# A change to a kernel

A Trainium2 kernel in raw Bass. Each change is traced through the code before it is run; then its result is given, and at the end why.

## The inputs

From the reference program:

~~~python
D_MODEL = 1024
BATCH = 1
SEQ = 512
DEPTH = 1
HGRN_KDIM = 128
HGRN_VDIM = 128
HGRN_HEADS = D_MODEL // HGRN_KDIM
HGRN_WIDTH = HGRN_HEADS * HGRN_KDIM
GLA_CHUNK = 64
SG_CHUNK = 128
SG_GROUP_CH = 128
SG_GROUPS = D_MODEL // SG_GROUP_CH
SG_WIDTH = SG_GROUPS * SG_GROUP_CH
IN_SPLITS = (HGRN_WIDTH, HGRN_WIDTH, HGRN_WIDTH, HGRN_WIDTH, HGRN_WIDTH,
             SG_WIDTH, SG_WIDTH, SG_WIDTH, D_MODEL, D_MODEL)
IN_WIDTH = 5 * HGRN_WIDTH + 3 * SG_WIDTH + 2 * D_MODEL
RMS_EPS = 1e-6
LN_EPS = 1e-5
LB_FLOOR = 1e-20
CHUNK = 64
MIX_WIDTH = D_MODEL
POOL_WIDTH = MIX_WIDTH // 2
POOL_WINDOWS = (2, 4, 8, 16)
POOL_GROUP = POOL_WIDTH // len(POOL_WINDOWS)
ATTN_HEADS = 8
HEAD_DIM = (MIX_WIDTH - POOL_WIDTH) // ATTN_HEADS
ATTN_WIDTH = ATTN_HEADS * HEAD_DIM
IDX_HEADS = 8
IDX_DIM = 64
TOPK_MAX = 256
Q_BLOCK = 128
ROPE_THETA = 10000.0
MEM_TOKENS = 256
MEM_HEADS = 4
MEM_HEAD_DIM = 128
MEM_WIDTH = MEM_HEADS * MEM_HEAD_DIM
N_GROUPS = 4
EXPERTS_PER_GROUP = 8
def setup_inputs(seed=0):
    out = dict(first_inputs(seed))
    for name, value in second_inputs(seed + 1).items():
        if name != "x":
            out[name + "_2"] = value
    return out
def setup_inputs(seed=0):
    import zlib
    import numpy as np
    out = dict(_drawn_inputs(seed))
    spreads = {}
    factors = {'ln_b': 3.783,
     'q_norm_2': 5.612,
     'k_norm_2': 4.76,
     'idx_k_norm_2': 3.475,
     'xattn_norm_2': 5.247,
     'mem_norm_2': 4.311,
     'xattn_q_norm_2': 5.267,
     'xattn_k_norm_2': 7.776,
     'router_group_b_2': 19.16,
     'router_expert_b_2': 35.247,
     'ffn_norm_2': 8.0}
    for name, (base, spread) in spreads.items():
        noise = np.random.default_rng([zlib.crc32(name.encode()), seed]).standard_normal(out[name].shape)
        drawn = base * np.exp(spread * noise) if base else spread * noise
        out[name] = __import__('jax').numpy.asarray(drawn.astype(out[name].dtype))
    for name, factor in factors.items():
        out[name] = (out[name] * factor).astype(out[name].dtype)
    return out
~~~

## The kernel

This version passes the check below. Parts that the changes do not touch are left out, as marked.

~~~python
from contextlib import ExitStack
import numpy as np
import concourse.bass as bass
from concourse import mybir
ALU = mybir.AluOpType
ACT = mybir.ActivationFunctionType
AX_X = mybir.AxisListType.X
F32 = mybir.dt.float32
I32 = mybir.dt.int32
P = 128
T = 512
D = 1024
KT = D // P
NB = T // P
# ... lines 15 to 23 left out
MEM = 256
FF = 256
EXPERTS = 32
EPG = 8
CAP = 64
PAIRS = EXPERTS // 2
SLOT_ROUNDS = T // CAP
# ... lines 31 to 65 left out
def slot_value(unit):
    kind, n = unit
    if kind == "p":
        return 16 * (n // QKV + 1)
    if kind == "v":
        return 16 * (n // 4 + 1)
    slot, before = UG_SLOT[unit]
# ... lines 73 to 78 stand in the diff
    def __call__(self, ins):
        ins.then_inc(self.sem, 1)
        self.n += 1
# ... lines 82 to 86 left out
def flat(ap):
    return ap.rearrange("p a c -> p (a c)")
class Core:
    def __init__(self, nc, ctx, dram):
        self.nc, self.ctx, self.dram = nc, ctx, dram
        self.names = 0
        self.scope, self.held = ExitStack(), []
# ... lines 94 to 101 stand in the diff
        self.held.append(handle)
        return handle
    def recycle(self):
        runs = []
        for n in sorted(h.num for h in self.held):
            if runs and runs[-1][1] == n:
                runs[-1][1] = n + 1
            else:
                runs.append([n, n + 1])
        with self.nc.Block() as block:
            @block.gpsimd
            def _(pool):
                for a, b in runs:
                    pool.sem_clear(range(a, b))
        self.scope.close()
        self.scope, self.held = ExitStack(), []
    def slot(self, j):
        return self.W[:, j, :].rearrange("p (k c) -> p k c", c=P)
    def first_tiles(self, name, slots, kt=KT):
        def issue(sp, free):
            for i, j in enumerate(slots):
                free(j)
                sp.dma_start(self.W[:, j, 0:kt * P], self.dram[name][i]).then_inc(self.w_in[j], 16)
        return issue
    def first_group(self, name, n):
        def issue(sp, free):
            for j in range(n):
                free(j)
                sp.dma_start(self.W[:, j, :], self.dram[name][0:1, :, j, :].rearrange("h p c -> p (h c)"))\
                    .then_inc(self.w_in[j], 16)
        return issue
    def whole(self, name, base, n, c):
        def issue(sp, free):
            free(base + n - 1)
# ... lines 136 to 172 stand in the diff
    nc, dram = core.nc, core.dram
    core.ones = ctx.enter_context(nc.sbuf_tensor("ones", [P, P], F32))
    core.ident = ctx.enter_context(nc.sbuf_tensor("ident", [P, P], F32))
    core.cols = ctx.enter_context(nc.sbuf_tensor("cols", [P, NCOLS], F32))
    core.eps = ctx.enter_context(nc.sbuf_tensor("eps", [P, 3], F32))
    core.spare = ctx.enter_context(nc.sbuf_tensor("spare", [P, 4], F32))
    core.xT = ctx.enter_context(nc.sbuf_tensor("xT", [P, KT, T], F32))
    core.hT = ctx.enter_context(nc.sbuf_tensor("hT", [P, KT, T], F32))
    loaded = core.sem("constants_loaded")
    with nc.Block() as block:
        @block.sync
        def _(sp):
            sp.dma_start(core.xT[:], dram["xT"][:]).then_inc(loaded, 16)
# ... lines 186 to 195 left out
def col(core, name, k=0):
    c = COLS[name] + k
    return core.cols[:, c:c + 1]
def rms_norm(core, src, dst, kt, n, weight, ahead=()):
    nc = core.nc
    sq_ready, sum_ready, rs_ready = core.sem("sq_ready"), core.sem("sum_ready"), core.sem("rs_ready")
    with (nc.sbuf_tensor(f"sq{core.names}", [P, kt, n], F32) as sq,
          nc.sbuf_tensor(f"rs{core.names}", [P, n], F32) as rs,
          nc.psum_tensor(f"sum{core.names}", [P, 512], F32) as total, nc.Block() as block):
# ... lines 205 to 209 left out
        def _(act):
            nc.scalar.preload_act_table_set(LN_EXP)
            for k in range(kt):
                nc.scalar.activation(sq[:, k], src[:, k], ACT.Square).then_inc(sq_ready, 1)
# ... lines 214 to 217 left out
            nc.scalar.activation(rs[:], rs[:], ACT.Exp, scale=-0.5).then_inc(rs_ready, 1)
# ... lines 219 to 230 left out
def gla_stage(core, yaT, vg, uT, gT):
    nc, dram, hT = core.nc, core.dram, core.hT
    F_, B_, Q_, G_, V_ = range(QKV)
    scale = float(P) ** -0.5
    with ExitStack() as ctx:
        def sb(name, shape, dt=F32):
            return ctx.enter_context(nc.sbuf_tensor("gla_" + name, shape, dt))
        def ps(name, shape):
            return ctx.enter_context(nc.psum_tensor("gla_" + name, shape, F32))
# ... lines 240 to 254 left out
        S = sb("states", [P, 6, P])
        ed = sb("edge_decay", [P, 2, NB])
        sq = sb("sq", [P, T])
        rs = sq
# ... lines 259 to 269 left out
        proj_done, evac = core.sem("proj_done"), core.sem("evacuated")
# ... lines 271 to 279 left out
        w0 = list(core.w_n)
        with nc.Block() as block:
# ... lines 282 to 535 left out
            def operands(dve, i, chain, previous, exponents_next, sums_next):
# ... lines 537 to 551 left out
                def level_log(l):
                    half = P >> (l + 1)
# ... lines 554 to 562 left out
                def level_scale(l):
                    half = P >> (l + 1)
# ... lines 565 to 675 left out
def blend_stage(core, yaT, vg, uT, gT, mT, xr, ahead=()):
    nc, dram, hT = core.nc, core.dram, core.hT
    with ExitStack() as ctx:
        def sb(name, shape):
            return ctx.enter_context(nc.sbuf_tensor("bl_" + name, shape, F32))
# ... lines 681 to 692 left out
        w0 = list(core.w_n)
        TILES = 4 * KT
        FIRST_MIX = 6
        with nc.Block() as block:
# ... lines 697 to 709 left out
            def merge_tile(pe, m):
# ... lines 711 to 717 left out
                src = hT if m % 2 == 0 else yaT if m < 2 * KT else uT
# ... lines 719 to 803 left out
def residual_stage(core, name, kt, src, x_from=None):
    nc, dram = core.nc, core.dram
    w = dram[name]
    J = 4
    with nc.psum_tensor(name + "_p", [P, J, 512], F32) as pp, nc.Block() as block:
        done, added = [core.sem("proj") for _ in range(J)], core.sem("added")
        w0 = list(core.w_n)
# ... lines 811 to 836 left out
def residual_norm_stage(core, name, src, weight, x_from=None, first=None, rs1=None, scale=None, mem=None, before=(),
                        ahead=()):
    nc, dram, xT = core.nc, core.dram, core.xT
    w = dram[name]
    J = 4
    with ExitStack() as ctx:
        def sb(n, shape):
            return ctx.enter_context(nc.sbuf_tensor(f"rn_{n}{core.names}", shape, F32))
        def ps(n, shape):
            return ctx.enter_context(nc.psum_tensor(f"rn_p_{n}{core.names}", shape, F32))
        sq, acc, accw, rs = sb("sq", [P, 2, T]), sb("acc", [P, T]), sb("acc_w", [P, T]), sb("rs", [P, T])
# ... lines 848 to 856 left out
        w0 = list(core.w_n)
# ... lines 858 to 966 left out
def mid_stage(core, bias, v2, y2, y2T, qkT, u, ahead=()):
    nc, dram, hT = core.nc, core.dram, core.hT
# ... lines 969 to 971 left out
    with ExitStack() as ctx:
        def sb(n, shape):
            return ctx.enter_context(nc.sbuf_tensor("mid_" + n, shape, F32))
        def ps(n, shape):
            return ctx.enter_context(nc.psum_tensor("mid_p_" + n, shape, F32))
# ... lines 977 to 980 left out
        zk, sq, rs, tmp = sb("zk", [P, T]), sb("sq", [P, 2, T]), sb("rs", [P, 4, T]), sb("tmp", [P, T])
        rel, acc, best = sb("rel", [P, 3, T]), [sb(f"acc_{b}", [P, (b + 1) * P]) for b in (1, 2, 3)], sb("best", [P, 3, 8])
        pw, pp, pss, pr = ps("proj", [P, 2, 512]), ps("score", [P, 3, 512]), ps("sum", [P, 512]), ps("rot", [P, 2, 512])
        aux, proj_done, proj_out, sq_done, ss_done, rs_done, zn_done, dup_done, rot_done, rot_used, out_done = (
# ... lines 985 to 988 left out
        w0 = list(core.w_n)
# ... lines 990 to 993 left out
        filled = [16, 16, 16, 16, 32, *[16] * 8, *[48] * NB, 32, 32]
# ... lines 995 to 1206 left out
    for j, n in enumerate((48, 16, 16, 16, 32, 32, *[16] * 6)):
        core.w_n[j] += n
def cross_stage(core, qT, kT, v, oT, ahead=()):
    nc, hT = core.nc, core.hT
    H, MB = 4, MEM // P
    scale = float(P) ** -0.5
    with ExitStack() as ctx:
        def sb(n, shape):
# ... lines 1215 to 1221 stand in the diff
        q_done, sq_done, ss_done, rs_done, zn_done, s_done, nm_done, p_done, n_done, t_done, t_out, o_done, y_out, dch, ach = (
            core.sem("cr_" + n) for n in ("q", "squares", "sums", "rs", "q_normed", "scores", "negmax", "probs", "normed",
                                          "turned", "turned_out", "o_done", "y_out", "dve_chain", "act_chain"))
        w0 = list(core.w_n)
        with nc.Block() as block:
# ... lines 1227 to 1231 left out
            def _(pe):
                def project(h, half):
                    if half == 0:
                        pe.wait_ge(core.w_in[h], w0[h] + 16)
# ... lines 1236 to 1242 left out
                def sums(h):
# ... lines 1244 to 1246 left out
                    nc.tensor.matmul(pss[:], core.ones[:], sq[:, h % 2], start=True, stop=True).then_inc(ss_done, 1)
# ... lines 1248 to 1254 left out
                def turn(h):
                    pe.wait_ge(n_done, h + 1)
                    for c in range(MB):
                        if h:
                            pe.wait_ge(t_out, MB * (h - 1) + c + 1)
                        for b in range(NB):
                            last = nc.tensor.transpose(pT[:, c, b * P:(b + 1) * P], pr[:, h % 2, b, c * P:(c + 1) * P],
                                                       core.ident[:])
                        last.then_inc(t_done, 1)
# ... lines 1264 to 1296 left out
            def _(act):
                chain = Chain(act, ach)
                def query(h):
# ... lines 1300 to 1303 left out
                    nc.scalar.activation(sq[:, h % 2], pq[:, h % 2, :], ACT.Square).then_inc(sq_done, 1)
                def inverse(h):
# ... lines 1306 to 1309 left out
                    nc.scalar.activation(rs[:, h % 2], rs[:, h % 2], ACT.Exp, scale=-0.5).then_inc(rs_done, 1)
# ... lines 1311 to 1379 left out
def sparse_attention_stage(core, qkT, v, bias, yT, first, u, y2, memT, kmT, vm, ahead=()):
    nc, dram, hT = core.nc, core.dram, core.hT
# ... lines 1382 to 1385 left out
    with ExitStack() as ctx:
        def sb(n, shape):
            return ctx.enter_context(nc.sbuf_tensor("sa_" + n, shape, F32))
# ... lines 1389 to 1396 left out
        sq, rs = y2[:, 0:2], y2[:, 2:4]
# ... lines 1398 to 1406 left out
        w0 = list(core.w_n)
        wv = core.wide(4, 4, T)
        with nc.Block() as block:
# ... lines 1410 to 1418 left out
            def _(pe):
# ... lines 1420 to 1429 left out
                def turn(i):
                    t, b = units[i]
                    pe.wait_ge(n_done, i + 1)
                    for hh in range(2):
                        x = 2 * i + hh
                        if x >= RINGT:
                            pe.wait_ge(t_out, x - RINGT + 1)
                        for c in range(b + 1):
                            last = nc.tensor.transpose(pT[:, x % RINGT, c * P:(c + 1) * P],
                                                       pr[:, i % RINGP, hh, c * P:(c + 1) * P], core.ident[:])
                        last.then_inc(t_done, 1)
# ... lines 1441 to 1671 left out
def moe_front_stage(core, omT, x_rows, gate, most, ix, ixg, hg, hg_in):
    nc, dram, xT = core.nc, core.dram, core.xT
    G = EXPERTS // EPG
    XK = 4
    UNITS_N = SLOT_ROUNDS * EXPERTS
    h_rows = core.hT[:].rearrange("p k t -> p (k t)").rearrange("p (n d) -> p n d", d=D)
    with ExitStack() as ctx:
        def sb(n, shape, dt=F32):
            return ctx.enter_context(nc.sbuf_tensor("mf_" + n, shape, dt))
        def ps(n, shape):
# ... lines 1682 to 1695 stand in the diff
        pC = pt[:, 256:256 + EXPERTS]
        ptl = pt[:, 0:NB * 36].rearrange("p (n c) -> p n c", c=36)
        pRn = pR[:, 0:NB * EXPERTS].rearrange("p (n e) -> p n e", e=EXPERTS)
        aux, wr_in, wr_ready, proj_done, added = (core.sem(n) for n in ("aux", "router_loaded", "router_scaled", "xo_done", "x_added"))
        turned, rows_out, sq_out, ss_ready, rs_ready = (core.sem(n) for n in (
            "x_turned", "x_rows_out", "squares", "squares_summed", "rs"))
# ... lines 1702 to 1706 left out
        w0 = list(core.w_n)
        with nc.Block() as block:
            @block.sync
            def _(sp):
                sp.dma_start(wr[:], dram["w_router"].rearrange("p (k c) -> p k c", c=36)).then_inc(wr_in, 16)
                for j in range(4, KT):
                    sp.dma_start(core.W[:, j, 0:XK * P], dram["w_xo"][j]).then_inc(core.w_in[j], 16)
                sp.dma_start(br[:], dram["router_b"][0:1].partition_broadcast(P)).then_inc(aux, 16)
                sp.dma_start(desc[:], dram["moe_table"][:, 0:32]).then_inc(aux, 16)
# ... lines 1716 to 1732 stand in the diff
                    pe.wait_ge(core.w_in[i], w0[i] + 16)
                    if i >= 2:
                        pe.wait_ge(added, i - 1)
                    for k in range(XK):
                        last = nc.tensor.matmul(pp[:, i % 2, :], core.slot(i)[:, k, :], omT[:, k, :], start=(k == 0),
                                                stop=(k == XK - 1))
                    last.then_inc(proj_done, 1)
                def follow(i):
# ... lines 1741 to 1743 left out
                    for n in range(NB):
                        last = nc.tensor.transpose(pX[:, i % 2, n * P:(n + 1) * P], xT[:, i, n * P:(n + 1) * P],
# ... lines 1746 to 1782 left out
            def _(act):
# ... lines 1784 to 1803 left out
                nc.scalar.activation(rs[:], s1[:], ACT.Ln, bias=core.eps[:, 0:1], scale=1.0 / D).then_inc(rs_ready, 1)
                act.wait_ge(rs_ready, 1)
                nc.scalar.activation(rs[:], rs[:], ACT.Exp, scale=-0.5).then_inc(rs_ready, 1)
                act.wait_ge(rs_ready, 2)
                for n in range(NB):
                    nc.scalar.activation(h_rows[:, n], x_rows[:, n], ACT.Copy, scale=rs[:, n:n + 1]).then_inc(h_scaled, 1)
# ... lines 1810 to 1824 left out
            def _(dve):
# ... lines 1826 to 1843 left out
                for i in range(KT):
                    dve.wait_ge(proj_done, i + 1)
                    nc.vector.tensor_tensor(xT[:, i], xT[:, i], pp[:, i % 2, :], ALU.add).then_inc(added, 1)
# ... lines 1847 to 1849 left out
                nc.vector.tensor_reduce(s1[:], ss[:], AX_X, ALU.add).then_inc(ss_ready, 1)
# ... lines 1851 to 1896 left out
                nc.vector.tensor_scalar(ixg[:, 0:PAIRS], ix[:, 0:PAIRS], 1, None, ALU.arith_shift_right).then_inc(ix_ready, 1)
# ... lines 1898 to 1915 left out
def experts_stage(core, most, ix, ixg, hg, hg_in):
    nc, dram = core.nc, core.dram
    with ExitStack() as ctx:
        def sb(n, shape, dt=F32):
            return ctx.enter_context(nc.sbuf_tensor("ex_" + n, shape, dt))
        ixc = sb("ix", [P, 7], I32)
        hgT = sb("rowsT", [P, KT, P])
        sa, hid, hidT = sb("silu", [P, 2, FF]), sb("hidden", [P, 2, FF]), sb("hiddenT", [P, 2, FF])
        ys = sb("y", [P, 2, D])
        preset = sb("preset", [P, 16])
        pG = ctx.enter_context(nc.psum_tensor("ex_p_gu", [P, 2, 512], F32))
        pT = ctx.enter_context(nc.psum_tensor("ex_p_T", [P, 2, 512], F32))
        pH = ctx.enter_context(nc.psum_tensor("ex_p_H", [P, 512], F32))
        pY = ctx.enter_context(nc.psum_tensor("ex_p_Y", [P, 2, 512], F32))
        y_out, y_free = [core.sem("y_stored"), core.sem("y_stored")], core.sem("y_free")
# ... lines 1931 to 1965 stand in the diff
                        run(r)
            @block.gpsimd
            def _(pool):
                def column(src, u):
                    return src[:, u:u + 1] if isinstance(u, int) else src[:, bass.ds(u, 1)]
                def gather(u, e):
                    pool.wait_ge(t_done, u + 1)
                    chain(nc.gpsimd.tensor_copy(ixc[:, e:e + 1], column(ixg, u)))
                    nc.gpsimd.indirect_dma_start(
                        out=hg[:, e, :], out_offset=None, in_=core.h_rows[:],
                        in_offset=bass.IndirectOffsetOnAxis(ap=ixc[:, e:e + 1], axis=0),
                        bounds_check=T - 1, oob_is_err=False).then_inc(hg_in[e], 16)
                def scatter(u, e):
                    own = ixc[:, 2 + e:3 + e]
                    chain(nc.gpsimd.tensor_copy(own, column(ix, u)))
                    pool.wait_ge(ya, u + 2)
                    nc.gpsimd.tensor_tensor(ixc[:, 4:5], own, own, ALU.add)
                    pool.wait_ge(yb, u + 2)
                    nc.gpsimd.tensor_tensor(ixc[:, 5:6], own, own, ALU.add)
                    nc.gpsimd.indirect_dma_start(
                        out=core.Y[:], out_offset=bass.IndirectOffsetOnAxis(ap=ixc[:, 2 + e:3 + e], axis=0),
                        in_=ys[:, e, :], in_offset=None, bounds_check=2 * T - 1, oob_is_err=False).then_inc(y_out[e], 16)
                def y_is_out(e, value):
                    pool.wait_ge(y_out[e], value)
                    nc.gpsimd.tensor_tensor(ixc[:, 6:7], ixc[:, 2 + e:3 + e], ixc[:, 2 + e:3 + e], ALU.add).then_inc(y_free, 1)
                def run(r):
# ... lines 1992 to 1994 left out
                    scatter(first, 0)
# ... lines 1996 to 1998 left out
                    with pool.Fori(0, n // 2 - 1) as i:
                        u = pool.snap(i * 2 + (first + 1))
                        out = pool.snap(i * 16 + 16 * (h + 1))
                        gather(u + 3, 0)
                        scatter(u, 1)
                        y_is_out(0, out)
                        gather(u + 4, 1)
                        scatter(u + 1, 0)
# ... lines 2007 to 2014 stand in the diff
                gather(1, 1)
                gather(2, 0)
                chain.restart()
                run(0)
                pool.wait_ge(y_out[1], 16 * (PAIRS // 2))
                for e in range(2):
                    pool.wait_ge(hg_in[e], 16 * (PAIRS // 2 + 2 - e))
                with pool.If(pool.value_load(most[0:1, 0:1], min_val=0, max_val=T) > CAP):
                    with pool.Fori(1, SLOT_ROUNDS) as r:
                        run(r)
                    pool.wait_ge(y_out[1], 16 * (SLOT_ROUNDS * PAIRS // 2))
                    for e in range(2):
                        pool.wait_ge(hg_in[e], 16 * (SLOT_ROUNDS * PAIRS // 2 + 2 - e))
            @block.tensor
            def _(pe):
                def turn(u, e, seq):
                    pe.wait_ge(hg_in[e], seq)
                    pe.wait_ge(ta_out, u + 1)
                    pe.wait_ge(tb_out, u + 1)
                    for k in range(KT):
# ... lines 2035 to 2050 stand in the diff
                    pe.wait_ge(hid_done, u + 3)
                    pe.wait_ge(hT_done, u + 1)
                    for f in range(FF // P):
# ... lines 2054 to 2061 stand in the diff
                    for half in range(2):
                        for f in range(FF // P):
# ... lines 2064 to 2107 stand in the diff
                    with pe.Fori(1, SLOT_ROUNDS) as r:
                        run(r)
            @block.scalar
            def _(act):
                def silu(u, e):
                    act.wait_ge(gu_done, u + 1)
                    act.wait_ge(hid_done, u + 1)
                    nc.scalar.activation(sa[:, e], pG[:, e, 0:FF], ACT.Silu).then_inc(silu_done, 1)
                def copy_y(u, e):
                    act.wait_ge(d_done, u + 1)
                    act.wait_ge(y_free, u + 1)
# ... lines 2119 to 2137 left out
            def _(dve):
                chain = Chain(dve, dch)
                def copy_rows(u):
                    dve.wait_ge(t_done, u + 3)
                    if not (isinstance(u, int) and u == 0):
                        dve.wait_ge(gu_done, u)
                    for a, out in enumerate((ta_out, tb_out)):
                        ffn = core.cols[:, COLS["ffn"] + 4 * a:COLS["ffn"] + 4 * a + 4]
                        nc.vector.tensor_tensor(hgT[:, 4 * a:4 * a + 4, :], pT[:, a, :].rearrange("p (k c) -> p k c", c=P),
                                                ffn.unsqueeze(2).to_broadcast([P, 4, P]), ALU.mult).then_inc(out, 1)
                def hidden(u, e):
# ... lines 2149 to 2151 left out
                    nc.vector.tensor_tensor(hid[:, e], sa[:, e], pG[:, e, FF:2 * FF], ALU.mult).then_inc(hid_done, 1)
                def copy_hidden(u, e):
                    dve.wait_ge(th_done, u + 1)
                    nc.vector.tensor_copy(hidT[:, e], pH[:, 0:FF]).then_inc(hT_done, 1)
                def copy_y(u, e):
                    dve.wait_ge(d_done, u + 1)
                    dve.wait_ge(y_free, u + 1)
                    nc.vector.tensor_copy(ys[:, e, 512:1024], pY[:, 1, :]).then_inc(yb, 1)
                def run(r):
                    first, n = r * PAIRS, PAIRS
                    hidden(first, 0)
                    copy_rows(first + 1)
                    copy_hidden(first, 0)
                    with dve.Fori(0, n // 2 - 1) as i:
                        u = dve.snap(i * 2 + (first + 1))
                        hidden(u, 1)
                        copy_rows(u + 1)
                        copy_y(u - 1, 0)
                        copy_hidden(u, 1)
                        hidden(u + 1, 0)
                        copy_rows(u + 2)
                        copy_y(u, 1)
# ... lines 2174 to 2183 stand in the diff
                copy_rows(0)
                run(0)
                with dve.If(dve.value_load(most[0:1, 0:1], min_val=0, max_val=T) > CAP):
                    with dve.Fori(1, SLOT_ROUNDS) as r:
                        run(r)
def combine_stage(core, x_rows, gate, out):
    nc = core.nc
    rows = core.Y.rearrange("(n p c) d -> n p c d", p=P, c=2)
    g = core.W2[:, 0:2 * NB, :].rearrange("p (n c) d -> p n c d", c=2)
    with nc.Block() as block:
# ... lines 2194 to 2196 left out
        def _(sp):
            for n in range(NB):
                sp.dma_start(g[:, n], rows[n]).then_inc(got[n], 16)
# ... lines 2200 to 2212 left out
def build(nc, dram, out):
    with ExitStack() as ctx:
        core = Core(nc, ctx, dram)
        load_constants(core, ctx)
        rs1 = ctx.enter_context(nc.sbuf_tensor("rs_final", [P, T], F32))
        core.W3 = ctx.enter_context(nc.sbuf_tensor("weight_slots_3", [P, 4, KT * P], F32))
        room3 = core.W3[:].rearrange("p s c -> p (s c)")
        yaT = room3.rearrange("p (k t) -> p k t", t=T)
        kmT = room3[:, 0:4 * MEM].rearrange("p (h m) -> p h m", m=MEM)
        vm = room3[:, 4 * MEM:4 * MEM + 2 * T].rearrange("p (m d) -> p m d", d=T)
        memT = room3[:, 4 * T:8 * T].rearrange("p (k m) -> p k m", m=MEM)
        omT = room3[:, 4 * T:8 * T].rearrange("p (h t) -> p h t", t=T)
        with ExitStack() as first:
            vg = first.enter_context(nc.sbuf_tensor("v_rows", [P, NB, D], F32))
            gT = core.W[:, 0:4, :].rearrange("p s c -> p (s c)").rearrange("p (g t) -> p g t", t=T)
            def opening(sp, free):
                sp.dma_start(core.wide(5, 4, 512), dram["w_v"][0]).then_inc(core.w_in[5], 16)
                for n in range(3):
                    sp.dma_start(core.W[:, 9 + n, :], dram["w_u"][n]).then_inc(core.w_in[9 + n], 16)
# ... lines 2232 to 2242 left out
        with ExitStack() as mix:
            def sb(name, shape):
                return mix.enter_context(nc.sbuf_tensor(name, shape, F32))
# ... lines 2246 to 2251 left out
            mid_stage(core, bias, v2, y2, y2T, qkT, pool_u, [
                core.first_tiles("w_pool_in", range(4, 8)), core.first_tiles("w_xk", range(8, 12))])
            core.recycle()
            sparse_attention_stage(core, qkT, v2, bias, y2T, 4, pool_u, y2, memT, kmT, vm, [
                core.first_tiles("w_out2", range(4))])
            core.recycle()
            residual_norm_stage(core, "w_out2", y2T, "xattn", rs1=rs1[:], scale="final",
                                ahead=[core.first_tiles("w_xq", range(4))])
        with ExitStack() as moe:
            def sb(name, shape, dt=F32):
                return moe.enter_context(nc.sbuf_tensor(name, shape, dt))
# ... lines 2263 to 2278 stand in the diff
def _tiles(w):
    k, c = w.shape
    return np.ascontiguousarray(w.reshape(k // P, P, c // P, P).transpose(2, 1, 0, 3)).reshape(c // P, P, k)
def _rows(w):
    return np.ascontiguousarray(w.reshape(w.shape[0] // P, P, w.shape[1]).transpose(1, 0, 2))
def layout(inputs):
    a = {k: np.asarray(v) for k, v in inputs.items()}
    arr = {"xT": _rows(np.ascontiguousarray(a["x"][0].T))}
# ... lines 2287 to 2310 left out
    gw, uw, dw = (a[f"expert_w_{n}_2"][0] for n in ("gate", "up", "down"))
    gu = np.concatenate([gw.reshape(EXPERTS, KT, P, FF), uw.reshape(EXPERTS, KT, P, FF)], 3)
# ... lines 2313 to 2315 left out
    arr["w_xo"] = _tiles(a["xattn_wo_2"][0])
# ... lines 2317 to 2327 left out
def shape_constants():
# ... lines 2329 to 2332 left out
    for l in range(LEVELS):
        half = P >> (l + 1)
        masks[:, l] = ((s[:, None] // (2 * half)) == (s[None] // (2 * half))) & ((s[:, None] // half) != (s[None] // half))
    masks[:, LEVELS] = np.eye(P)
    half = 32
# ... lines 2338 to 2362 left out
def kernel(**inputs):
# ... lines 2364 to 2367 left out
    dram = {k[3:]: nc.dram_tensor(k, v.shape, mybir.dt.from_np(v.dtype), kind="ExternalInput").ap()
# ... lines 2369 to 2373 left out
~~~

## The check

Each version is built for the chip and then run in the instruction-level simulator with its race detector on. The run must end, and the outputs must be finite and agree with the reference within bounds. A version can fail by a data race, a semaphore race, a deadlock, NaN or inf, wrong values, a read of memory that it has not written, or a refusal by the build. The simulator fills memory that was never written with NaN and refuses most reads of bytes that still belong to an earlier tile.

## Change 1, to the kernel above

~~~diff
--- before.py
+++ after.py
@@ -73,6 +73,12 @@
     if slot == 5:
         return 16 * (3 if before[0] == "v" else 4)
     return 16 if before is None or before[0] == "v" else 16 + slot_value(before)
+PLACES = 10
+PARTS = [("g", 0, 0), ("g", 0, 1)]
+for _u in range(1, PAIRS):
+    PARTS += [("g", _u, 0), ("g", _u, 1), ("d", _u - 1, 0)]
+PARTS.append(("d", PAIRS - 1, 0))
+PART_AT = {part: n for n, part in enumerate(PARTS)}
 class Chain:
     def __init__(self, eng, sem):
         self.eng, self.sem, self.n = eng, sem, 0
@@ -94,8 +100,7 @@
         self.W = ctx.enter_context(nc.sbuf_tensor("weight_slots", [P, SLOTS, KT * P], F32))
         self.w_in = [ctx.enter_context(nc.semaphore(f"weight_slot_{j}")) for j in range(SLOTS)]
         self.w_n = [0] * SLOTS
-        self.gu_in = [[ctx.enter_context(nc.semaphore(f"gate_up_in_{e}{h}")) for h in range(2)] for e in range(3)]
-        self.dn_in = [ctx.enter_context(nc.semaphore(f"down_in_{e}")) for e in range(3)]
+        self.place_in = [ctx.enter_context(nc.semaphore(f"place_in_{i}")) for i in range(PLACES)]
     def sem(self, name):
         self.names += 1
         handle = self.scope.enter_context(self.nc.semaphore(f"{name}_{self.names}"))
@@ -136,37 +141,32 @@
             sp.dma_start(self.wide(base, n, c), self.dram[name].rearrange("p (k c) -> p k c", c=c))\
                 .then_inc(self.w_in[base], 16)
         return issue
-    def place_gu(self, e, h):
-        if e == 2:
-            return (self.xT, self.hT)[h][:].rearrange("p k t -> p (k t)").rearrange("p (s c) -> p s c", c=KT * P)
-        return (self.W2, self.W)[e][:, 4 * h:4 * h + 4, :]
-    def place_dn(self, e):
-        return self.W3[:] if e == 2 else (self.W2, self.W)[e][:, 8:12, :]
-    def pair_gu(self, e, h):
-        return self.place_gu(e, h).rearrange("p s c -> p (s c)").rearrange("p (x k c) -> p x k c", x=2, c=2 * FF)
-    def pair_dn(self, e):
-        return self.place_dn(e).rearrange("p s c -> p (s c)").rearrange("p (x f c) -> p x f c", x=2, c=D)
-    def load_pair_gu_half(self, sp, e, h, gu_src):
-        sp.dma_start(self.place_gu(e, h), gu_src[h]).then_inc(self.gu_in[e][h], 16)
-    def load_pair_gu(self, sp, e, gu_src):
-        for h in range(2):
-            self.load_pair_gu_half(sp, e, h, gu_src)
-    def load_pair_dn(self, sp, e, dn_src):
-        sp.dma_start(self.place_dn(e), dn_src).then_inc(self.dn_in[e], 16)
-    def pair_weights(self, x):
-        def flat_src(ap):
-            return ap.rearrange("x p c -> p (x c)").rearrange("p (s c) -> p s c", c=KT * P)
-        return [flat_src(self.dram["w_gu"][bass.ds(x, 1), :, h, :]) for h in range(2)], \
-            flat_src(self.dram["w_dn"][bass.ds(x, 1)])
-    def first_pair(self, sp, free):
-        gu_src, dn_src = self.pair_weights(0)
-        self.load_pair_gu(sp, 0, gu_src)
-        self.load_pair_dn(sp, 0, dn_src)
-    def first_pairs(self, sp, free):
-        for e in range(2):
-            gu_src, dn_src = self.pair_weights(e)
-            self.load_pair_gu(sp, e, gu_src)
-            self.load_pair_dn(sp, e, dn_src)
+    def place(self, i):
+        def quarters(t):
+            return t[:].rearrange("p k t -> p (k t)").rearrange("p (s c) -> p s c", c=KT * P)
+        if i < 6:
+            j = (0, 4, 8, 8, 0, 4)[i]
+            return (self.W2 if i < 3 else self.W)[:, j:j + 4, :]
+        return (self.W3[:], quarters(self.xT), quarters(self.hT), self.W4[:])[i - 6]
+    def as_gate_up(self, i):
+        return self.place(i).rearrange("p s c -> p (s c)").rearrange("p (x k c) -> p x k c", x=2, c=2 * FF)
+    def as_down(self, i):
+        return self.place(i).rearrange("p s c -> p (s c)").rearrange("p (x f c) -> p x f c", x=2, c=D)
+    def load_gate_up(self, sp, i, pair, h):
+        src = self.dram["w_gu"][bass.ds(pair, 1), :, h, :].rearrange("x p c -> p (x c)").rearrange("p (s c) -> p s c", c=KT * P)
+        sp.dma_start(self.place(i), src).then_inc(self.place_in[i], 16)
+    def load_down(self, sp, i, pair):
+        src = self.dram["w_dn"][bass.ds(pair, 1)].rearrange("x p c -> p (x c)").rearrange("p (s c) -> p s c", c=KT * P)
+        sp.dma_start(self.place(i), src).then_inc(self.place_in[i], 16)
+    def load_part(self, sp, c):
+        kind, u, h = PARTS[c]
+        if kind == "g":
+            self.load_gate_up(sp, c % PLACES, u, h)
+        else:
+            self.load_down(sp, c % PLACES, u)
+    def first_parts(self, sp, free):
+        for c in range(4):
+            self.load_part(sp, c)
     def wide(self, j, n, c):
         return self.W[:, j:j + n, :].rearrange("p s c -> p (s c)").rearrange("p (k c) -> p k c", c=c)
 def load_constants(core, ctx):
@@ -1215,7 +1215,7 @@
             return ctx.enter_context(nc.sbuf_tensor("cr_" + n, shape, F32))
         def ps(n, shape):
             return ctx.enter_context(nc.psum_tensor("cr_p_" + n, shape, F32))
-        sq, rs = sb("sq", [P, 2, T]), sb("rs", [P, 2, T])
+        sq, rs = (core.W4[:, n, :].rearrange("p (i t) -> p i t", t=T) for n in range(2))
         pr, prT = sb("probs", [P, 2, NB, MEM]), sb("probsT", [P, 2, MB, T])
         mx, nm, sm, rc = (sb(n, [P, H, NB]) for n in ("max", "negmax", "sum", "rec"))
         pq, pss, pS, pT, pO = ps("q", [P, 2, 512]), ps("sum", [P, 512]), ps("S", [P, NB, MEM]), ps("T", [P, MB, 512]), ps("O", [P, 512])
@@ -1682,14 +1682,15 @@
             return ctx.enter_context(nc.psum_tensor("mf_p_" + n, shape, F32))
         wr, br, desc, ids = sb("router", [P, KT, 36]), sb("bias", [P, 36]), sb("desc", [P, 32]), sb("ids", [P, 2 * NB])
         before, iota = sb("before", [P, P]), sb("iota", [P, UNITS_N])
-        sq, ss, s1, rs = sb("sq", [P, NB, 512]), sb("ss", [P, NB, 3]), sb("ss_all", [P, NB]), sb("rs", [P, NB])
+        sq = flat(core.W4[:, 0:2, :]).rearrange("p (n c) -> p n c", c=512)
+        ss, s1, rs = sb("ss", [P, NB, 3]), sb("ss_all", [P, NB]), sb("rs", [P, NB])
         zT, logits = sb("zT", [36, T]), sb("logits", [P, NB, 36])
         gx, gk, go = sb("gx", [P, NB, G]), sb("gk", [P, NB, G]), sb("go", [P, NB, G])
         em, ek, A = (sb(n, [P, NB, EXPERTS]) for n in ("em", "ek", "A"))
         Ac, O, OR = sb("A_before", [P, NB + 1, EXPERTS]), sb("chosen", [P, 2, NB, EXPERTS]), sb("ranks", [P, 2, NB, EXPERTS])
         m = sb("m", [P, 8, NB])
         at, rank, rnd, slot, unit = (sb(n, [P, 2 * NB]) for n in ("at", "rank", "round", "slot", "unit"))
-        at_slot, at_unit = sb("at_slot", [P, 2 * NB, CAP]), flat(sq).rearrange("p (j e) -> p j e", e=UNITS_N)
+        at_slot, at_unit = sb("at_slot", [P, 2 * NB, CAP]), flat(core.W4[:, 0:2, :]).rearrange("p (j e) -> p j e", e=UNITS_N)
         unit_id, slot_id = sb("unit_id", [P, 2 * NB, EXPERTS]), sb("slot_id", [P, 2 * NB, CAP])
         pp, pX, pz = ps("out", [P, 2, 512]), ps("rows", [P, 2, 512]), ps("router", [P, 512])
         pt, pR, pL = ps("logits", [P, 512]), ps("before", [P, 512]), ps("list", [P, 512])
@@ -1716,17 +1717,15 @@
                 sp.dma_start(ids[:], dram["moe_table"][:, 64:64 + 2 * NB]).then_inc(aux, 16)
                 sp.dma_start(before[:], dram["before"][:]).then_inc(aux, 16)
                 sp.dma_start(iota[:], dram["moe_iota"][:]).then_inc(aux, 16)
-                gu_src, dn_src = core.pair_weights(1)
-                gu_src2, dn_src2 = core.pair_weights(2)
-                core.load_pair_dn(sp, 1, dn_src)
-                for h in range(2):
-                    sp.wait_ge(proj_done, 4 * (h + 1))
-                    core.load_pair_gu_half(sp, 1, h, gu_src)
-                core.load_pair_dn(sp, 2, dn_src2)
+                sp.wait_ge(proj_done, 4)
+                core.load_part(sp, 4)
+                sp.wait_ge(proj_done, KT)
+                core.load_part(sp, 5)
+                core.load_part(sp, 6)
                 sp.wait_ge(z_done, 1)
-                core.load_pair_gu_half(sp, 2, 0, gu_src2)
+                core.load_part(sp, 7)
                 sp.wait_ge(h_stored, 16 * NB)
-                core.load_pair_gu_half(sp, 2, 1, gu_src2)
+                core.load_part(sp, 8)
             @block.tensor
             def _(pe):
                 def project(i):
@@ -1931,35 +1930,37 @@
         ix_ready, t_done, ta_out, tb_out, gu_done, silu_done, hid_done, th_done, hT_done, d_done, ya, yb = (
             core.sem(n) for n in ("ix_ready", "rows_turned", "turned_a", "turned_b", "gate_up", "silu", "hidden",
                                   "hidden_turned", "hiddenT", "down", "y_a", "y_b"))
-        gw, dw = core.gu_in, core.dn_in
-        gu = [[core.pair_gu(e, h) for h in range(2)] for e in range(3)]
-        dn = [core.pair_dn(e) for e in range(3)]
-        fills = [len(range(e, PAIRS, 3)) for e in range(3)]
+        place_in = core.place_in
+        fills = [len(range(i, len(PARTS), PLACES)) for i in range(PLACES)]
+        gu_at, dn_at = ((0, 1), (2, 3)), (4, 5)
         dch, ach = core.sem("dve_chain"), core.sem("act_chain")
         with nc.Block() as block:
             @block.sync
             def _(sp):
                 def first_round():
-                    for u in range(PAIRS):
-                        if u + 3 < PAIRS:
-                            gu_src, dn_src = core.pair_weights(u + 3)
-                            sp.wait_ge(gu_done, u + 1)
-                            core.load_pair_gu(sp, u % 3, gu_src)
-                            sp.wait_ge(d_done, u + 1)
-                            core.load_pair_dn(sp, u % 3, dn_src)
+                    core.load_part(sp, PLACES - 1)
+                    for c in range(PLACES, len(PARTS)):
+                        kind, u, h = PARTS[c - PLACES]
+                        sp.wait_ge(gu_done if kind == "g" else d_done, u + 1)
+                        core.load_part(sp, c)
+                def load_pair(e, pair):
+                    for h in range(2):
+                        core.load_gate_up(sp, gu_at[e][h], pair, h)
+                    return pair
                 def run(r):
                     first, n = r * PAIRS, PAIRS
                     sp.wait_ge(gu_done, first)
                     sp.wait_ge(d_done, first)
-                    core.first_pairs(sp, None)
+                    for e in range(2):
+                        load_pair(e, e)
+                        core.load_down(sp, dn_at[e], e)
                     with sp.Fori(0, n // 2 - 1) as i:
                         for e in range(2):
-                            gu_src, dn_src = core.pair_weights(i * 2 + (2 + e))
                             done = sp.snap(i * 2 + (first + e + 1))
                             sp.wait_ge(gu_done, done)
-                            core.load_pair_gu(sp, e, gu_src)
+                            pair = load_pair(e, sp.snap(i * 2 + (2 + e)))
                             sp.wait_ge(d_done, done)
-                            core.load_pair_dn(sp, e, dn_src)
+                            core.load_down(sp, dn_at[e], pair)
                 first_round()
                 with sp.If(sp.value_load(most[0:1, 0:1], min_val=0, max_val=T) > CAP):
                     with sp.Fori(1, SLOT_ROUNDS) as r:
@@ -2007,8 +2008,9 @@
                         y_is_out(1, out)
                         chain.restart()
                     u = first + n - 1
+                    pool.wait_ge(y_free, u + 1)
+                    scatter(u, 1)
                     gather(u + 3, 0)
-                    scatter(u, 1)
                     y_is_out(0, (h + n // 2) * 16)
                     chain.restart()
                 chain = Chain(pool, ix_ready)
@@ -2035,16 +2037,16 @@
                         last = nc.tensor.transpose(pT[:, k // 4, (k % 4) * P:(k % 4 + 1) * P],
                                                    hg[:, e, k * P:(k + 1) * P], core.ident[:])
                     last.then_inc(t_done, 1)
-                def gate_up(u, e, b, w):
+                def gate_up(u, e, at, w):
                     pe.wait_ge(ta_out, u + 2)
                     pe.wait_ge(tb_out, u + 2)
                     pe.wait_ge(hid_done, u + 1)
                     for k in range(KT):
                         if k % 4 == 0:
-                            pe.wait_ge(gw[b][k // 4], w)
+                            pe.wait_ge(place_in[at[k // 4]], w[k // 4])
                         for x in range(2):
                             rows = slice(CAP * x, CAP * x + CAP)
-                            last = nc.tensor.matmul(pG[rows, e, :], hgT[:, k, rows], gu[b][k // 4][:, x, k % 4, :],
+                            last = nc.tensor.matmul(pG[rows, e, :], hgT[:, k, rows], core.as_gate_up(at[k // 4])[:, x, k % 4, :],
                                                     start=(k == 0), stop=(k == KT - 1))
                     last.then_inc(gu_done, 1)
                 def turn_hidden(u, e):
@@ -2054,8 +2056,8 @@
                         last = nc.tensor.transpose(pH[:, f * P:(f + 1) * P], hid[:, e, f * P:(f + 1) * P],
                                                    core.ident[:])
                     last.then_inc(th_done, 1)
-                def down(u, e, b, w):
-                    pe.wait_ge(dw[b], w)
+                def down(u, e, at, w):
+                    pe.wait_ge(place_in[at], w)
                     pe.wait_ge(hT_done, u + 2)
                     pe.wait_ge(ya, u + 1)
                     pe.wait_ge(yb, u + 1)
@@ -2064,44 +2066,56 @@
                             for x in range(2):
                                 rows = slice(CAP * x, CAP * x + CAP)
                                 last = nc.tensor.matmul(pY[rows, half, :], hidT[:, e, f * P + CAP * x:f * P + CAP * x + CAP],
-                                                        dn[b][:, x, f, half * 512:half * 512 + 512], start=(f == 0),
+                                                        core.as_down(at)[:, x, f, half * 512:half * 512 + 512], start=(f == 0),
                                                         stop=(f == FF // P - 1))
                     last.then_inc(d_done, 1)
+                def filled_first(c):
+                    return 16 * (c // PLACES + 1)
+                def gate_up_first(u):
+                    at = [PART_AT["g", u, h] for h in range(2)]
+                    gate_up(u, u % 2, [c % PLACES for c in at], [filled_first(c) for c in at])
+                def down_first(u):
+                    c = PART_AT["d", u, 0]
+                    down(u, u % 2, c % PLACES, filled_first(c))
                 def first_round():
                     for u in range(PAIRS):
-                        gate_up(u, u % 2, u % 3, 16 * (u // 3 + 1))
-                        turn(u + 1, (u + 1) % 2, 16 * ((u + 1) // 2 + 1))
+                        gate_up_first(u)
+                        if u + 1 < PAIRS:
+                            turn(u + 1, (u + 1) % 2, 16 * ((u + 1) // 2 + 1))
                         if u:
-                            down(u - 1, (u - 1) % 2, (u - 1) % 3, 16 * ((u - 1) // 3 + 1))
+                            down_first(u - 1)
                         turn_hidden(u, u % 2)
-                    u = PAIRS - 1
-                    down(u, u % 2, u % 3, 16 * (u // 3 + 1))
+                    down_first(PAIRS - 1)
+                    turn(PAIRS, 0, 16 * (PAIRS // 2 + 1))
                 def run(r):
                     first, n = r * PAIRS, PAIRS
                     h = r * (PAIRS // 2)
-                    def filled(b, i):
-                        return i * 16 + (r * (16 * (PAIRS // 2)) + 16 * (fills[b] - PAIRS // 2 + 1))
-                    gate_up(first, 0, 0, filled(0, 0))
+                    def filled(at, i):
+                        return i * 16 + (r * (16 * (PAIRS // 2)) + 16 * (fills[at] - PAIRS // 2 + 1))
+                    def gate_up_at(u, e, i):
+                        gate_up(u, e, gu_at[e], [pe.snap(filled(at, i)) for at in gu_at[e]])
+                    def down_at(u, e, i):
+                        down(u, e, dn_at[e], pe.snap(filled(dn_at[e], i)))
+                    gate_up_at(first, 0, 0)
                     turn(first + 1, 1, 16 * (h + 1))
                     turn_hidden(first, 0)
                     with pe.Fori(0, n // 2 - 1) as i:
                         u = pe.snap(i * 2 + (first + 1))
                         w = pe.snap(i * 16 + 16 * (h + 1))
-                        w0, w1 = pe.snap(filled(0, i)), pe.snap(filled(1, i))
-                        gate_up(u, 1, 1, w1)
+                        gate_up_at(u, 1, i)
                         turn(u + 1, 0, w + 16)
-                        down(u - 1, 0, 0, w0)
+                        down_at(u - 1, 0, i)
                         turn_hidden(u, 1)
-                        gate_up(u + 1, 0, 0, w0 + 16)
+                        gate_up_at(u + 1, 0, i + 1)
                         turn(u + 2, 1, w + 16)
-                        down(u, 1, 1, w1)
+                        down_at(u, 1, i)
                         turn_hidden(u + 1, 0)
                     u, w = first + n - 1, 16 * (h + n // 2)
-                    gate_up(u, 1, 1, filled(1, n // 2 - 1))
+                    gate_up_at(u, 1, n // 2 - 1)
+                    down_at(u - 1, 0, n // 2 - 1)
+                    turn_hidden(u, 1)
+                    down_at(u, 1, n // 2 - 1)
                     turn(u + 1, 0, w + 16)
-                    down(u - 1, 0, 0, filled(0, n // 2 - 1))
-                    turn_hidden(u, 1)
-                    down(u, 1, 1, filled(1, n // 2 - 1))
                 turn(0, 0, 16)
                 first_round()
                 with pe.If(pe.value_load(most[0:1, 0:1], min_val=0, max_val=T) > CAP):
@@ -2174,10 +2188,10 @@
                         copy_hidden(u + 1, 0)
                     u = first + n - 1
                     hidden(u, 1)
-                    copy_rows(u + 1)
                     copy_y(u - 1, 0)
                     copy_hidden(u, 1)
                     copy_y(u, 1)
+                    copy_rows(u + 1)
                 for j, (s, n) in enumerate(((ta_out, 1), (tb_out, 1), (t_done, 2), (hid_done, 2), (hT_done, 1), (ya, 1),
                                             (yb, 1), (y_free, 2))):
                     nc.vector.memset(preset[:, j:j + 1], 0.0).then_inc(s, n)
@@ -2263,16 +2277,16 @@
             core.h_rows = nc.dram_tensor("h_rows", [T, D], F32).ap()
             core.Y = nc.dram_tensor("expert_rows", [2 * T, D], F32).ap()
             core.W2 = sb("weight_slots_2", [P, SLOTS, KT * P])
+            core.W4 = sb("weight_slots_4", [P, 4, KT * P])
             x_rows, hg = sb("x_rows", [P, NB, D]), sb("ex_rows", [P, 2, D])
             gate = sb("gate", [P, NB, 2])
             most, ix, ixg = sb("most", [P, 1], I32), sb("ix_all", [P, P], I32), sb("ix_rows", [P, P + 3], I32)
             hg_in = [moe.enter_context(nc.semaphore(f"rows_in_{e}")) for e in range(2)]
             qmT = x_rows[:].rearrange("p n (a c) -> p (n a) c", c=T)[:, 0:4]
-            cross_stage(core, qmT, kmT, vm, omT, [core.first_pair, core.first_tiles("w_xo", range(4), 4)])
+            cross_stage(core, qmT, kmT, vm, omT, [core.first_parts, core.first_tiles("w_xo", range(4), 4)])
             core.recycle()
             moe_front_stage(core, omT, x_rows, gate, most, ix, ixg, hg, hg_in)
             experts_stage(core, most, ix, ixg, hg, hg_in)
-            core.recycle()
             combine_stage(core, x_rows, gate, out)
 def _vec(a):
     return np.asarray(a).reshape(-1, P).T
~~~

### Trace

1. Hunks in order.
 - PLACES, PARTS, PART_AT: a flat list of weight parts.
 - Core: `gu_in`/`dn_in` (9 semaphores) become `place_in` (10).
 - Loaders: `place(i)` over W2, W, W3, xT, hT and the new W4.
 - cross_stage: `sq`, `rs` become views of W4 rows 0 and 1.
 - moe_front_stage: `sq`, `at_unit` become views of W4 rows 0:2; sync loads parts 4 to 8.
 - experts_stage sync: ring of ten places, then later rounds on places 0 to 5.
 - Pool tail: scatter before gather, plus a wait on `y_free`.
 - PE: `gate_up`/`down` index places; the last `turn` moves to the end.
 - DVE tail: `copy_rows(u + 1)` moves last.
 - build: W4 allocated, `first_parts` passed, one `core.recycle()` removed.

2. PARTS by hand. PAIRS = 16. Indices 0,1 = g0; then g(u,0) at 3u-1, g(u,1) at 3u, d(u-1) at 3u+1. So 4 = d0, 5,6 = g2, 7 = d1, 8,9 = g3, 44,45 = g15, 46 = d14, 47 = d15. Length is 48. PE uses them in the order gate_up(u), down(u-1), which is the list order.

3. Shapes. A place is [P,4,1024], 4096 floats. `as_gate_up` needs 2*4*512 = 4096 and `as_down` 2*2*1024 = 4096. `quarters` turns [P,8,512] into [P,4,1024]. W4[:, n, :] gives [P,2,512], as `sq[:, h % 2]` expects. W4[:, 0:2] gives 2048 = NB*512 = 8*256. All agree.

4. Space, per partition at experts_stage.
 - W, W2: 49152 each. W3, W4, xT, hT: 16384 each. Sum 163840.
 - x_rows 16384, hg 8192, rs_final 2048, ones and ident 1024: 191488.
 - eps 12, spare 16, gate 32, most 4, ix 512, ixg 524: 192588.
 - ixc 28, hgT 4096, sa/hid/hidT 6144, ys 8192, preset 64: 211112.
 
 The Trainium skill's SBUF page gives about 208 KiB usable, about 212,800 bytes. That leaves about 1,700 for `cols` and padding. `cols` is NCOLS*4; NCOLS is in left-out lines, but it holds weight columns of about eight per vector, so some hundreds of bytes. It fits unless NCOLS nears 430. Printed moe_front tensors total about 15.5 KB and cross about 16.6 KB, both under the experts' 18524. Tight, but no overflow shows.

5. Does part 3 overwrite W[8:12] while it is still needed? `first_parts` ignores `free` and writes W[:, 8:12] during cross. Cross waits on `core.w_in[h]` for h 0..3, filled by `first_tiles("w_xq", range(4))`; its ahead list fills slots 0..3 with w_xo. Slots 8 to 11 were last named for w_xk, filled in mid and used in the sparse stage, whose blocks have ended. Residual_norm's slots are left out, but its block also ends before cross. Nothing printed reads 8..11 afterwards.

6. moe_front loads. Part 4 goes to W[0:4] after `proj_done` 4: projections 0..3 read `core.slot(i)`, done. Part 5 to W[4:8] and part 6 to W3 come after `proj_done` 8; slots 4..7 and omT in W3 are read only by those projections. xT after `z_done` and hT after `h_stored` keep the waits that the removed lines used. The removed early load into W[8:12] is replaced by step 5.

7. W4. Cross's sq/rs and front's sq/at_unit finish in their own blocks. Part 9 is loaded at the start of `first_round` in the experts block. Front's sync loads stop at 8, so nothing writes W4 under sq.

8. Ring. Load c >= 10 waits for the user of c-10: c=10 waits gu_done 1, c=14 waits d_done 1 (d0), c=47 reuses place 7 after part 37 (d11), d_done 12. gu_done and d_done are not preset, so u+1 means completed. PE's wait is 16*(c//10+1): part 9 waits 16, part 47 waits 80. One place never has two loads in flight, since PE consumed the previous one first. Waits only point backwards in PARTS, so no cycle.

9. Later rounds. Places 0..5 each took 5 first-round fills. `filled(at, 0)` at r=1 is 128+16*(5-8+1) = 96, the sixth fill; r=2 gives 224, the fourteenth. Sync makes one fill plus seven in the loop, 8 per round. Start waits gu_done and d_done >= 16r, so every old reader is done. In-loop `done` = 2i+first+e+1 matches pair first+2i+e. PE uses `i + 1` for the next even gate_up, 16 more. Extra `pe.snap` calls use registers; the Trainium skill does not say how many there are.

10. Does the moved `turn(PAIRS)` close a cycle? t_done is preset to 2, so turn(v) gives v+3. Round 0 tail on PE: gate_up(15), down(14), turn_hidden(15), down(15), turn(16). DVE: hidden(15), copy_y(14), copy_hidden(15), copy_y(15), copy_rows(16).
 - gate_up(15) needs ta_out 17 = copy_rows(15), in the loop's last trip (u=13, u+2).
 - down(14) needs hT_done 16 and ya 15: copy_hidden(14), copy_y(13).
 - down(15) needs hT_done 17 and ya 16, both earlier in DVE/ACT order.
 - turn(16) needs hg_in[0] >= 144: gathers 0,2,...,16 are nine; gather(16) is issued in Pool's loop at u=13, needing turn(14).
 - copy_rows(16) needs t_done 19 = turn(16), and gu_done 16.
 
 No cycle. The next round's gate_up(16) needs ta_out 18, given by copy_rows(16), ahead of hidden(16).

11. Pool tail. `pool.wait_ge(y_free, u + 1)` is 16: preset 2 plus 14 in the loop = 16, reachable. In round 1: 17 after the tail, 14 in the loop; one more must come from left-out lines, and the old copy_y(31) already required 32. scatter(15,1) overwrites ixc column 3; its former DMA reader is closed by `y_is_out(1, out)` with y_out[1] >= 112, and that instruction's own read of the column is closed by the new y_free wait, taking over the ordering that the intervening gather gave. ya 17 comes from copy_y(15), which needs only y_free 16, so Pool is not awaited in a circle. gather(18) waits t_done 19, so hg[:,0] and ixc column 0 are free. The final hg_in[0] count 160 is ten gathers; y_out[1] 128 is eight scatters.

12. Removed recycle. Combine takes fresh semaphores under new `self.names`; the printed count is far below 256. Its reads of core.Y follow Pool's y_out waits: e=0 by `y_is_out(0, ...)`, e=1 by the 128 wait. Its writes to W2[:, 0:8] follow PE's reads, and every place load was waited on by PE. Front to experts already relies on a plain block boundary. `place_in` is never in `held`, so the earlier recycle cannot clear a load in flight.

13. Weighing. No fault is found. The riskiest access is the early DMA into W[:, 8:12] in cross, closed by `first_tiles("w_xq", range(4))` with `core.w_in[h]`: cross uses slots 0..3 only. Residual risks are the about 1,700 spare bytes less `cols`, and left-out lines of Chain and Pool's prologue. The forecast is a pass.

Verdict before the run: it passes the check (chance of passing: 83 in 100).

### Result

The version passed the check. It also gave the right result on a Trainium2 chip.

## Why change 1 passed

A near version failed with a data race:

~~~text
RaceCondition: Single-core race (core 0)
WRITE(ex_ix) without proper synchronization with prior op READ(ex_ix) which is Pool instruction #114, but this WRITE is only synchronized with Pool instructions through #110.
Prior Instruction I-7349 :  PL TensorTensor wait:S[y_stored_158]>=R[Pool_tmp_7317] out=[dt.int32@ex_ix_set+6:[[7, 128], [1, 1]]] in=[dt.int32@ex_ix_set+3:[[7, 128], [1, 1]], dt.int32@ex_ix_set+3:[[7, 128], [1, 1]]] op=AluOpType.add  update:S[y_free_159]++1
Current Instruction I-7354 :  PL TensorCopy out=[dt.int32@ex_ix_set+3:[[7, 128], [1, 1]]] in=[dt.int32@ix_all_set+15:[[128, 128], [1, 1]]]  update:S[ix_ready_160]++1
~~~

From that version to this one:

~~~diff
--- before.py
+++ after.py
@@ -2009,4 +2009,5 @@
                         chain.restart()
                     u = first + n - 1
+                    pool.wait_ge(y_free, u + 1)
                     scatter(u, 1)
                     gather(u + 3, 0)
~~~

The weakest place is Pool's tail. The change moves `scatter(u, 1)` ahead of `gather(u + 3, 0)`, so the write `chain(nc.gpsimd.tensor_copy(own, column(ix, u)))` into column 3 of `ixc` comes directly after the loop's last `y_is_out(1, out)`. That instruction reads column 3 through both inputs and increments `y_free`.

The near version lacks `pool.wait_ge(y_free, u + 1)`. Its message names this pair: I-7349, the TensorTensor reading `ex_ix` at +3 and updating `y_free_159`, is Pool #114; I-7354, the TensorCopy from `ix_all` at +15, so u = 15, is synchronized only through #110. The rule, from the message, is that following on the same Pool queue does not order a write after an earlier read.

With the wait, u + 1 = 16: the preset gives 2 and seven trips give 14, so the value is reached only when the last `y_is_out(1, out)` has completed. Before the change, the gather's chained copy stood in between and likely gave that order; `Chain`'s waiting lines are left out. In the loop a gather still precedes each scatter.

The part ring also holds: each reload waits for its place's last reader.

The trace in hindsight. The forecast was right, and step 11 decided it: it named the `y_free` wait as taking over the order the intervening gather gave, with 2 + 14 = 16. The recounted part indices, fills (96, 224), `hg_in[0]` 144 and 160, `y_out[1]` 112 and 128 and the space sum 211112 all agree. Step 13 ranked the DMA into `W[:, 8:12]` as riskiest; the near version failed instead on `ixc` column 3. Step 4's size of `cols`, step 11's extra round-1 increment, step 12's "far below 256" and combine's semaphores rested on left-out lines or a guess. The pass settles space, registers and semaphore count for this build; whether the test's inputs entered the later rounds is not shown.

To carry over. When reordering Pool instructions, check whether the moved-away one carried the wait that separated an earlier read from the next write of the same column. If so, give the write a wait or an explicit drain; where the new wait is on the semaphore that the reader increments, as here, count that it needs that very increment.
